# A change to a kernel

A Trainium2 kernel in Tile. Each change is traced through the code before it is run; then its result is given, and at the end why.

## The inputs

From the reference program:

~~~python
D_MODEL = 1024
BATCH = 1
SEQ = 1024
DEPTH = 2
N_HEADS = 16
HEAD_DIM = D_MODEL // N_HEADS
HD = N_HEADS * HEAD_DIM
ROT_DIM = HEAD_DIM // 4
ROPE_THETA = 500000.0
Q_BLOCK = 128
N_KV_GROUPS = 2
HEADS_PER_GROUP = N_HEADS // N_KV_GROUPS
CMP_LEN = 32
CMP_STRIDE = 16
CMP_HIDDEN = 256
SLC_LEN = 64
SLC_TOPK = 16
WIN = 512
D_FF = 2816
CONV_W = 3
N_A_LAYERS = (DEPTH + 1) // 2
N_B_LAYERS = DEPTH // 2
RMS_EPS = 1e-6
NEG = -1e30
FORCED_SCORE = 1e6
FORGET_BIAS = 3.0
kernel_name = "yoco_fox_nsa_convffn"
_drawn_inputs = setup_inputs
def setup_inputs(seed: int = 0) -> dict:
    key = jax.random.key(seed)
    ks = jax.random.split(key, 32)
    f32 = jnp.float32
    nrm = lambda k, shape, s: jax.random.normal(k, shape, f32) * s
    gain = lambda k, shape: 1.0 + 0.02 * jax.random.normal(k, shape, f32)
    D, F, G = D_MODEL, D_FF, N_KV_GROUPS
    return {
        "x": jax.random.normal(ks[0], (BATCH, SEQ, D), f32),
        "positions": jnp.broadcast_to(jnp.arange(SEQ, dtype=jnp.int32), (BATCH, SEQ)),
        "a_norm": gain(ks[1], (N_A_LAYERS, D)),
        "a_w_in": nrm(ks[2], (N_A_LAYERS, D, 3 * HD + N_HEADS), D ** -0.5),
        "a_b_f": FORGET_BIAS + 0.1 * jax.random.normal(ks[3], (N_A_LAYERS, N_HEADS), f32),
        "a_q_gain": gain(ks[4], (N_A_LAYERS, HEAD_DIM)),
        "a_k_gain": gain(ks[5], (N_A_LAYERS, HEAD_DIM)),
        "a_w_out": nrm(ks[6], (N_A_LAYERS, HD, D), HD ** -0.5),
        "kv_norm": gain(ks[7], (D,)),
        "kv_w": nrm(ks[8], (D, 6 * G * HEAD_DIM), D ** -0.5),
        "kc_pe": nrm(ks[9], (CMP_LEN, HEAD_DIM), 0.02),
        "vc_pe": nrm(ks[10], (CMP_LEN, HEAD_DIM), 0.02),
        "kc_w1": nrm(ks[11], (CMP_LEN * HEAD_DIM, CMP_HIDDEN), (CMP_LEN * HEAD_DIM) ** -0.5),
        "kc_w2": nrm(ks[12], (CMP_HIDDEN, HEAD_DIM), CMP_HIDDEN ** -0.5),
        "vc_w1": nrm(ks[13], (CMP_LEN * HEAD_DIM, CMP_HIDDEN), (CMP_LEN * HEAD_DIM) ** -0.5),
        "vc_w2": nrm(ks[14], (CMP_HIDDEN, HEAD_DIM), CMP_HIDDEN ** -0.5),
        "kc_gain": gain(ks[15], (HEAD_DIM,)),
        "ks_gain": gain(ks[16], (HEAD_DIM,)),
        "kw_gain": gain(ks[17], (HEAD_DIM,)),
        "b_norm": gain(ks[18], (N_B_LAYERS, D)),
        "b_w_in": nrm(ks[19], (N_B_LAYERS, D, HD + 3 * N_HEADS), D ** -0.5),
        "b_b_gate": nrm(ks[20], (N_B_LAYERS, 3 * N_HEADS), 0.01),
        "b_q_gain": gain(ks[21], (N_B_LAYERS, HEAD_DIM)),
        "b_w_out": nrm(ks[22], (N_B_LAYERS, HD, D), HD ** -0.5),
        "f_norm": gain(ks[23], (DEPTH, D)),
        "f_w_up": nrm(ks[24], (DEPTH, D, 2 * F), D ** -0.5),
        "f_conv_w": nrm(ks[25], (DEPTH, CONV_W, 2 * F), CONV_W ** -0.5),
        "f_conv_b": nrm(ks[26], (DEPTH, 2 * F), 0.01),
        "f_w_down": nrm(ks[27], (DEPTH, F, D), F ** -0.5),
    }
def setup_inputs(seed=0):
    import zlib
    import numpy as np
    out = dict(_drawn_inputs(seed))
    spreads = {}
    factors = {'a_norm': 4.803,
     'a_q_gain': 8.0,
     'a_k_gain': 8.0,
     'kv_norm': 8.0,
     'kc_pe': 8.0,
     'vc_pe': 58.699,
     'kc_gain': 8.0,
     'ks_gain': 8.0,
     'kw_gain': 8.0,
     'b_norm': 8.0,
     'b_b_gate': 59.015,
     'b_q_gain': 8.0,
     'f_norm': 2.794,
     'f_conv_b': 5.599}
    for name, (base, spread) in spreads.items():
        noise = np.random.default_rng([zlib.crc32(name.encode()), seed]).standard_normal(out[name].shape)
        drawn = base * np.exp(spread * noise) if base else spread * noise
        out[name] = __import__('jax').numpy.asarray(drawn.astype(out[name].dtype))
    for name, factor in factors.items():
        out[name] = (out[name] * factor).astype(out[name].dtype)
    return out
~~~

## The kernel

This version passes the check below. Parts that the changes do not touch are left out, as marked.

~~~python
# ... lines 1 to 3 stand in the diff
from concourse import mybir
FT = mybir.dt.float32
FR = mybir.dt.float32r
BF = mybir.dt.bfloat16
I32 = mybir.dt.int32
AF = mybir.ActivationFunctionType
OP = mybir.AluOpType
AX = mybir.AxisListType
PSUM = bass.MemoryType.PSUM
DRAM = bass.MemoryType.DRAM
P = 128
T = 1024
D = 1024
NT = T // P
ND = D // P
H = 16
HD = 64
G = 2
F = 2816
# ... lines 23 to 25 left out
NCMP = (T - 32) // 16 + 1
ROPE_INV = [1.0, 0.1939227432012558, 0.03760603070259094, 0.007292664609849453, 0.0014142135623842478,
            0.00027424818836152554, 5.3182957344688475e-05, 1.0313385246263351e-05]
LOG1P = [1.0, -0.49999889731407166, 0.33329665660858154, -0.24951167404651642, 0.19661018252372742,
         -0.15263274312019348, 0.10532950609922409, -0.05626952648162842, 0.019487686455249786,
         -0.0031639994122087955]
C1, C2, C3 = 6.28125, 0.0019350051879882812, 3.0199159819e-7
MAGIC = 12582912.0
PI = 3.1415925
# ... lines 35 to 40 stand in the diff
    def __init__(self, tc, A):
        self.tc, self.nc, self.A = tc, tc.nc, A
    def pool(self, name, bufs=1, side=None, space=None):
        kw = {"space": space} if space is not None else {}
        if space is not DRAM:
            kw["reuse_waits"] = "tile"
        return self.tc.tile_pool(name=name, bufs=bufs, side=side, **kw)
    def mm3(self, out, a, b, start, stop):
        mm = self.nc.tensor.matmul
        mm(out, a[0], b[0], start=start, stop=False)
        mm(out, a[0], b[1], start=False, stop=False)
        mm(out, a[1], b[0], start=False, stop=stop)
    def split(self, src, hi, lo, lo_eng=None):
        nc = self.nc
        nc.scalar.copy(hi, src)
        (lo_eng or nc.vector).tensor_tensor(lo, src, f32(hi), op=OP.subtract)
    def pcopy(self, out, src):
        self.nc.gpsimd.tensor_scalar(out, src, 1.0, 0.0, op0=OP.mult, op1=OP.add)
    def rstd(self, pool, ss, n, inv, p=P):
# ... lines 60 to 64 left out
        nc.vector.tensor_scalar(v, ss, inv, EPS, op0=OP.mult, op1=OP.add)
# ... lines 66 to 69 left out
        nc.vector.tensor_scalar(t, t, -0.5, 1.5, op0=OP.mult, op1=OP.add)
        nc.vector.tensor_mul(r, y, t)
        return r
    def consts(self, cp, tp, pp):
# ... lines 74 to 76 left out
        self.ident = cp.tile([P, P], FT, name="ident")
        nc.vector.tensor_scalar(self.ident, io, 0.0, None, op0=OP.is_equal)
        self.identb = cp.tile([P, P], BF, name="identb")
        nc.vector.tensor_scalar(self.identb, io, 0.0, None, op0=OP.is_equal)
# ... lines 81 to 87 left out
        self.mask_c = cp.tile([P, nb], BF, name="mask_c")
        nc.vector.tensor_scalar(self.mask_c, io[:, :nb], 0.0, NEG, op0=OP.is_gt, op1=OP.mult)
    def exp_tables(self, after):
        with self.tc.issue_after(after.ins):
            self.nc.scalar.preload_act_table_set("natural_log_exp_and_others")
    def zeros(self, cp):
        nc = self.nc
        self.one = cp.tile([P, 1], FT, name="one")
        nc.vector.memset(self.one, 1.0)
        self.gain_q = cp.tile([P, 1], FT, name="gain_q")
        self.zero = cp.tile([P, 1], FT, name="zero")
        nc.vector.memset(self.zero, 0.0)
    def bcast(self, pool, ap, n, name):
        t = pool.tile([P, n], FT, name=name)
        self.nc.sync.dma_start(t, ap[None, :].to_broadcast([P, n]))
# ... lines 103 to 107 left out
        ps = pp.tile([P, 512], FT, name="ps_t", tag="ps_t")
# ... lines 109 to 114 left out
        return [p.tile(shape, FR, name=f"{name}_{x}", tag=f"w{tag}_{x}") for x in "hl"]
    def wraw(self, shape):
        return self.wp.tile(shape, FT, name="w_raw", tag="w_raw")
    def wblock(self, lp, parts, engines=None):
# ... lines 119 to 121 left out
        for c in range(4):
# ... lines 123 to 125 left out
            for src, c0, m, g in parts:
# ... lines 127 to 129 left out
                for k in range(2 if g is not None else 0):
                    gc = g[:, 2 * c + k:2 * c + k + 1]
# ... lines 132 to 143 left out
    def norm_T(self, sp, pp, src, i, xT, gain=None, tag="nt_xg", bufs=2, wide=False):
        nc = self.nc
        xg = sp.tile([P, D], FT, name="nt_xg", tag=tag, bufs=bufs)
        ss = sp.tile([P, 1], FT, name="nt_ss", bufs=2)
        nc.scalar.activation(xg, src, AF.Square, accum_out=ss)
# ... lines 149 to 154 left out
    def T_split(self, pp, xg, xT, i, wide=False):
        nc = self.nc
        n = 8 if wide else 4
        for c in range(0, 8, n):
            if wide:
                ps = pp.tile([P, T], FT, name="ps_u", tag="ps_u").rearrange("p (k t) -> p k t", t=P)
            else:
                ps = pp.tile([P, 512], FT, name="ps_t", tag="ps_t").rearrange("p (k t) -> p k t", t=P)
            for k in range(n):
                nc.tensor.transpose(ps[:, k], xg[:, (c + k) * P:(c + k + 1) * P], self.ident)
            self.split(ps, xT[0][:, c:c + n, i * P:(i + 1) * P], xT[1][:, c:c + n, i * P:(i + 1) * P])
    def fox_in(self, xT, qT, kT, vS, extras):
        nc, A = self.nc, self.A
        w_in = A["a_w_in"][0]
        with self.pool("fi_s", 2) as sp, self.pool("fi_w", 3) as wp, \
# ... lines 170 to 179 left out
            def gate():
# ... lines 181 to 189 left out
                    ps = pm.tile([P, 512], FT, name="ps_m")
# ... lines 191 to 221 left out
                ps = pp.tile([P, 4, P], FT, name="ps_t", tag="ps_t")
# ... lines 223 to 235 left out
            def finish(kind, half, i, ps):
# ... lines 237 to 242 left out
                nc.scalar.copy(v[:, :, :HD], p3)
                nc.vector.tensor_tensor(v[:, :, HD:], p3, f32(v[:, :, :HD]), op=OP.subtract)
# ... lines 245 to 248 left out
            for n, b in enumerate(order):
                wt = self.wblock(wp, [(w_in, b * 512, 512, None)])
                kind, half = divmod(b, 2)
                if n == 0:
                    self.norm_T(sp, pp, x0, 0, xT, gain, "big", 5)
                for i in range(NT):
                    if n == 0 and i + 1 < NT:
                        self.norm_T(sp, pp, x_tile(i + 1), i + 1, xT, gain, "big", 5)
                    ps = pm.tile([P, 512], FT, name="ps_m")
# ... lines 258 to 261 left out
                if n == 1:
                    gate()
                if n == 2:
                    extras(sp, pp)
            if todo:
                todo()
    def head_norm(self, sp, ps, o, n):
        nc = self.nc
        nc.scalar.activation(o, ps, AF.Square)
        ss = sp.tile([P, n], FT, name="hn_ss")
        nc.vector.tensor_reduce(ss, o, axis=AX.X, op=OP.add)
        r = self.rstd(sp, ss, n, 1.0 / HD)
        nc.vector.tensor_tensor(o, ps, r[:, :, None].to_broadcast([P, n, HD]), op=OP.mult)
    def attn_pools(self, es, tbufs):
        en = es.enter_context
        self.ap_p = en(self.pool("at_p", 2))
        self.ap_t = en(self.pool("at_t", tbufs))
        self.ap_o = en(self.pool("at_o", 2))
        self.ap_f = en(self.pool("at_f", 1))
        self.ps_s = en(self.pool("at_ps", 2, space=PSUM))
        self.ps_t = en(self.pool("at_pt", 3, space=PSUM))
        self.ps_v = en(self.pool("at_pv", 1, space=PSUM))
        self.tick, self.due, self.fillers = 0, [], []
    def later(self, n, fn):
        self.due.append((self.tick + n, fn))
    def step(self):
        self.tick += 1
        while True:
            k = next((k for k, d in enumerate(self.due) if d[0] <= self.tick), None)
            if k is None:
                break
            self.due.pop(k)[1]()
        if self.tick % self.every == 0:
            self.fill()
    def fill(self):
        while self.fillers:
            try:
                next(self.fillers[0])
# ... lines 300 to 327 stand in the diff
        for r, b in enumerate(blocks):
            nc.tensor.transpose(ps[:, r * P:(r + 1) * P], b, self.ident)
        ph = self.ap_t.tile([P, 512], FR, name="ph")
        pl = self.ap_t.tile([P, 512], FR, name="pl")
        self.split(ps[:, :n], ph[:, :n], pl[:, :n])
        def product():
# ... lines 334 to 339 stand in the diff
        def pv():
            if not box:
# ... lines 342 to 372 stand in the diff
        for t in self.qbs:
            self.pcopy(t[HD:66, :], self.one[HD:66, :].to_broadcast([2, 512]))
        self.loaded = 0
    def fox_load(self, qT, kT, vS, h, g):
        nc, hp = self.nc, self.hp
        p, a = divmod(h, 2)
        n = 512 * (g + 1)
        qa = hp.tile([P, 512], FR, name="qa")
        ka = hp.tile([P, T], FR, name="ka")
        kb = hp.tile([66, T], FR, name="kb")
# ... lines 383 to 385 left out
        ql = slice(512 * g, 512 * (g + 1))
        ld = nc.sync.dma_start
        ld(f32(qa), qT[p, a, :, ql])
# ... lines 389 to 393 left out
        return qa, qb, ka, kb, v
    def fox_attn(self, qT, kT, vS, o_dram, wo_steps, early):
        nc = self.nc
        wo_steps = list(wo_steps)
        with ExitStack() as es:
            self.attn_pools(es, 4)
# ... lines 400 to 407 stand in the diff
                    n = (i + 1) * P
                    ps = self.ps_s.tile([P, T], FT, name="ps_s", tag="ps_s")
                    ql = slice(r * P, (r + 1) * P)
                    for lo in range(0, n, 512):
                        cl = slice(lo, min(n, lo + 512))
                        last = cl.stop == n
                        nc.tensor.matmul(ps[:, cl], qa[:, ql], ka[:, cl], start=True, stop=False)
                        nc.tensor.matmul(ps[:, cl], qb[:, ql], kb[:, cl], start=False, stop=not last)
# ... lines 416 to 437 stand in the diff
            def units():
                seq = [(h, g) for g in range(2) for h in range(H)]
                args = (qT, kT, vS)
                nxt = [self.fox_load(*args, *seq[0]), self.fox_load(*args, *seq[1])]
                for n, (h, g) in enumerate(seq):
                    yield unit(h, g, nxt.pop(0))
                    if n + 2 < len(seq):
# ... lines 445 to 451 stand in the diff
        for k in range(8):
            p = self.wp if k < 3 else lp
            tiles.append([p.tile([P, D], FR, name=f"wo_{x}", tag=f"wg_{x}" if k < 3 else f"wo{k}_{x}") for x in "hl"])
        def piece(k):
            r = self.wraw([P, D])
# ... lines 457 to 467 stand in the diff
            ps = pm.tile([P, 512], FT, name="ps_m", tag=mtag)
            for k in range(8):
                self.mm3(ps, (oh[:, k], ol[:, k]), (wo[k][0][:, cl], wo[k][1][:, cl]), k == 0, k == 7)
                if k == 7:
                    sink(ps, cl)
                if k % size == size - 1:
                    yield
    def early_tile(self, i, wo, src, res, h_dram):
        nc = self.nc
        def run():
            x = self.wraw([P, D])
            nc.sync.dma_start(x, res(i))
            def sink(ps, cl):
# ... lines 481 to 493 stand in the diff
        with self.pool("op_s", 2) as sp, self.pool("op_pt", 3, space=PSUM) as pp, self.pool("op_pm", 4, space=PSUM) as pm:
            gain = sp.tile([P, D], FT, name="gain_f", bufs=1)
            nc.sync.dma_start(gain, gain_ap[None, :].to_broadcast([P, D]))
            norms = list(range(NT))
            def norm():
                i = norms.pop(0)
                if i < done:
                    nc.sync.dma_start(h[:, i], h_dram[i])
                self.norm_T(sp, pp, h[:, i], i, xT, gain, bufs=2)
            def tile(i):
# ... lines 504 to 510 stand in the diff
                    next(g)
                if n + 1 < len(gens):
                    next(gens[n + 1])
                if norms[0] < done + n:
                    norm()
                for _ in g:
                    pass
            while norms:
                norm()
    def ffn(self, layer, xT, h, conv, out=None, tail=None):
# ... lines 521 to 524 left out
        with self.pool("ff_w", 3) as wp, self.pool("ff_a", 3) as ap, self.pool("ff_pu", 3, space=PSUM) as pu, \
                self.pool("ff_pd", 2, space=PSUM) as pd:
            def up(f):
                accs = []
                ws = []
                for s in range(2):
                    w = self.wraw([P, ND, P])
                    c0 = s * F + f * P
                    nc.sync.dma_start(w, w_up[:, c0:c0 + P].rearrange("(k p) f -> p k f", p=P))
                    wh, wl = self.wtile(0, None, [P, ND, P], "wu")
                    self.split(w, wh, wl, nc.gpsimd)
                    ws.append((wh, wl, pu.tile([P, T], FT, name="ps_u", tag="ps_u")))
                order = [(s, n) for s in range(2) for n in range(2)]
                if f == 0:
                    order.sort(key=lambda x: x[1])
                for s, n in order:
                    wh, wl, ps = ws[s]
                    cl = slice(n * 512, (n + 1) * 512)
                    for k in range(ND):
                        self.mm3(ps[:, cl], (wh[:, k], wl[:, k]), (xT[0][:, k, cl], xT[1][:, k, cl]), k == 0, k == ND - 1)
# ... lines 545 to 547 left out
                    acc = ap.tile([P, T], FT, name="acc", tag="acc", bufs=4)
                    nc.scalar.activation(acc, ps, AF.Identity, bias=cb[:, c:c + 1], scale=cw[2][:, c:c + 1])
                    for j, sh in ((1, 1), (0, 2)):
                        nc.vector.scalar_tensor_tensor(acc[:, sh:], ps[:, :T - sh], cw[j][:, c:c + 1], acc[:, sh:],
                                                       op0=OP.mult, op1=OP.add)
                    accs.append(acc)
# ... lines 554 to 556 left out
                gh = ap.tile([P, T], FR, name="gh")
                gl = ap.tile([P, T], FR, name="gl")
                self.split(ga, gh, gl)
# ... lines 560 to 563 left out
                self.split(w, wh, wl, nc.gpsimd)
                return (gh, gl), (wh, wl)
            def down(ch, last):
                for i in range(NT):
                    tl = slice(i * P, (i + 1) * P)
                    for c in range(2):
                        cl = slice(c * 512, (c + 1) * 512)
                        ps = pd.tile([P, 512], FT, name="ps_d")
                        for n, (g, w) in enumerate(ch):
                            self.mm3(ps, (g[0][:, tl], g[1][:, tl]), (w[0][:, cl], w[1][:, cl]), n == 0, n == len(ch) - 1)
# ... lines 574 to 588 left out
    def conv_params(self, cp, tp, pp, layer):
        A = self.A
# ... lines 591 to 599 left out
        ps = pp.tile([P, 512], FT, name="ps_t", tag="ps_t")
# ... lines 601 to 630 left out
    def rope_sin(self):
        self.rope = self.turns
        for t in self.turns:
            with self.tc.issue_after(self.silu.ins):
                last = self.nc.scalar.activation(t, t, AF.Sin)
        self.exp_tables(last)
    def rotate(self, sp, x, i, n, p=P, turn=None):
# ... lines 638 to 649 left out
    def head_norm_p(self, sp, ps, o, n, gain, p):
        nc = self.nc
        nc.scalar.activation(o, ps, AF.Square)
        ss = sp.tile([P, n], FT, name=f"hn_ss{n}")[:p]
        nc.vector.tensor_reduce(ss, o, axis=AX.X, op=OP.add)
# ... lines 655 to 658 left out
    def nsa_in(self, h_done, xT, kv, q_dram):
        nc, A = self.nc, self.A
        kv_w, w_in = A["kv_w"], A["b_w_in"][0]
        with self.pool("ni_c", 1) as cc, self.pool("ni_w", 2) as wp, self.pool("ni_s", 2) as sp, \
# ... lines 663 to 674 left out
            R = {c: cc.tile([P, 2 * T], FT, name=f"R_{c}") for c in ("kc", "vc")}
            def product(i, wt):
                ps = pm.tile([P, 512], FT, name="ps_m")
                self.wproduct(ps, xT, i, wt)
                return ps
            def split_k(src, br, i):
                tl = slice(i * P, (i + 1) * P)
                ps = pt.tile([P, 512], FT, name="ps_t", tag="ps_t")
                nc.tensor.transpose(ps[:, :P], src, self.ident)
                for g in range(G):
                    rows = slice(g * HD, (g + 1) * HD)
# ... lines 686 to 690 left out
            def split_v(ps, br, i):
                v = kv["v"][br]
                src = ps.rearrange("p (g d) -> p g d", d=HD)
# ... lines 694 to 707 left out
            for i in range(NT):
# ... lines 709 to 716 left out
                def turn(i, raw):
                    pr = pt.tile([P, 2, P], FT, name="ps_t", tag="ps_t")
                    for c in range(2):
                        nc.tensor.transpose(pr[:, c], raw[:, c * P:(c + 1) * P], self.ident)
                    for c, n in enumerate(("kc", "vc")):
                        for g in range(G):
                            rows = slice(g * HD, (g + 1) * HD)
                            t0 = g * T + i * P
# ... lines 725 to 742 left out
            for m, (t, x) in enumerate(((1, 0), (0, 1), (1, 1), (0, 0))):
                src = self.rope[t][:, :NT]
# ... lines 745 to 757 left out
                spill(q, i, b, pt.tile([P, 4, P], FT, name="ps_t", tag="ps_t"),
                      *(sp.tile([P, 4, P], FR, name=f"sp_{x}", bufs=1) for x in "hl"))
            def spill_later(q, i, b):
                four = lambda t: t.rearrange("p (r t) -> p r t", t=P)
                spill(q, i, b, four(self.ps_t.tile([P, 512], FT, name="ps_t", tag="ps_t")),
                      *(four(self.ap_t.tile([P, 512], FR, name=n)) for n in ("ph", "pl")))
                yield
            spills = []
            for b in range(2):
                wq = self.wblock(wp, [(w_in, b * 512, 512, g_b)])
                for n, i in enumerate(ORDER):
# ... lines 769 to 774 left out
                    last = b == 1 and n >= NT - LATE
# ... lines 776 to 790 left out
    def compress_steps(self, kv, sp, wp, cc, pt, pc, pe, R, gain):
        nc, A = self.nc, self.A
        M = 127
        nets = []
        st = {}
        for c in ("kc", "vc"):
            w1, w2 = A[f"{c}_w1"], A[f"{c}_w2"]
            def prep(m4, c=c, w1=w1):
# ... lines 799 to 801 left out
                self.split(w, wh, wl, nc.gpsimd)
                bh = sp.tile([P, 4, P], FR, name="b_h", tag="b_h", bufs=1)
                bl = sp.tile([P, 4, P], FR, name="b_l", tag="b_l", bufs=1)
                for k in range(4):
                    m = 4 * m4 + k
                    src = R[c][:, 2 * m:2 * m + 16 * (M - 1) + 1:16]
                    nc.scalar.activation(bh[:, k, :M], src, AF.Identity, bias=pe[c][:, m:m + 1])
                    nc.vector.scalar_tensor_tensor(bl[:, k, :M], src, pe[c][:, m:m + 1], f32(bh[:, k, :M]),
                                                   op0=OP.add, op1=OP.subtract)
                st[c, m4] = wh, wl, bh, bl
            def first(m4, c=c):
# ... lines 813 to 815 left out
                for k in range(4):
                    m = 4 * m4 + k
                    self.mm3(st[c][:M], (bh[:, k, :M], bl[:, k, :M]), (wh[:, k], wl[:, k]), m == 0, m == 15)
            def gelu(c=c):
# ... lines 820 to 822 left out
                nc.scalar.copy(y, ps)
                nc.vector.tensor_tensor(u, y, y, op=OP.mult)
                nc.vector.tensor_scalar(u, u, 0.044715, 1.0, op0=OP.mult, op1=OP.add)
# ... lines 826 to 828 left out
                nc.vector.tensor_scalar(u, u, 1.0, None, op0=OP.add)
                nc.vector.reciprocal(u, u)
                nc.vector.tensor_tensor(y, y, u, op=OP.mult)
                st[c, "y"] = y
            def turn_y(c=c, w2=w2):
                y = st[c, "y"]
                pr = pt.tile([P, 2, P], FT, name="ps_t", tag="ps_t")
                for k in range(2):
                    nc.tensor.transpose(pr[:, k, :M], y[:, k * P:(k + 1) * P], self.ident[:M, :M])
                yh = sp.tile([P, 2, P], FR, name="y_h", tag="b_h", bufs=1)
                yl = sp.tile([P, 2, P], FR, name="y_l", tag="b_l", bufs=1)
                self.split(pr[:, :, :M], yh[:, :, :M], yl[:, :, :M])
# ... lines 841 to 844 left out
                self.split(w, wh, wl)
                st[c, "o"] = yh, yl, wh, wl
            def second(c=c):
                yh, yl, wh, wl = st[c, "o"]
                po = pc.tile([P, 256], FT, name="ps_c")
                for k in range(2):
                    self.mm3(po[:M, :HD], (yh[:, k, :M], yl[:, k, :M]), (wh[:, k], wl[:, k]), k == 0, k == 1)
                if c == "kc":
                    kn = sp.tile([P, 1, HD], FT, name="kc_n", bufs=1)
                    self.head_norm_p(sp, po[:M, None, :HD], kn[:M], 1, gain[:M, None, :], M)
                    self.rotate(sp, kn[:M], NT, 1, M)
# ... lines 856 to 869 stand in the diff
            ps = pt.tile([P, 512], FT, name="ps_t", tag="ps_t")
            nc.tensor.transpose(ps[:HD, :M], kn[:M, 0, :], self.ident[:M, :M])
            kh, kl = kv["kc"]
            self.pcopy(kh[:, P - 1:], self.zero)
            self.pcopy(kl[:, P - 1:], self.zero)
            nc.scalar.copy(kh[:HD, :M], ps[:HD, :M])
            nc.vector.tensor_tensor(kl[:HD, :M], ps[:HD, :M], f32(kh[:HD, :M]), op=OP.subtract)
            self.pcopy(kh[HD:, :M], f32(kh[:HD, :M]))
            self.pcopy(kl[HD:, :M], f32(kl[:HD, :M]))
        def chain(*fs):
            return lambda: [f() for f in fs]
        part = lambda f, m: lambda: f(m)
        (p0, f0, g0, t0, s0), (p1, f1, g1, t1, s1) = nets
        return [part(p0, 0), *[chain(part(f0, m), part(p0, m + 1)) for m in range(3)], chain(part(f0, 3), g0), t0, s0,
                part(p1, 0), chain(keys, part(f1, 0), part(p1, 1)), *[chain(part(f1, m), part(p1, m + 1)) for m in (1, 2)],
                chain(part(f1, 3), g1), t1, s1]
    def nsa_attn(self, kv, q_dram, wo_steps, early, spills):
        nc = self.nc
        wo_steps = list(wo_steps)
        with ExitStack() as es:
            qp = es.enter_context(self.pool("na_q", 2))
            self.attn_pools(es, 3)
            self.fillers += spills
            gate = kv["gate"]
            def load(i, g):
# ... lines 895 to 907 stand in the diff
                def row(r):
                    hq = qa[:, 4 * b + r, :]
                    ps = self.ps_s.tile([P, 2, 512], FT, name="ps_s", tag="ps_s")
                    pt = pr[r] = self.ap_p.tile([P, T if br == 0 else 640], FT, name=f"pt{br}", bufs=4)
                    for x, (lo, hi) in enumerate(zip(cut[:-1], cut[1:])):
                        w = hi - lo
                        cl = slice(j0 * P + lo, j0 * P + hi)
                        first, last = edge and lo == 0, hi == n
                        nc.tensor.matmul(ps[:, x, :w], hq, kh[:, cl], start=True, stop=False)
                        nc.tensor.matmul(ps[:, x, :w], hq, kl[:, cl], start=False, stop=not (first or last))
                        if first:
                            nc.tensor.matmul(ps[:, x, :P], self.identb, self.mask_e, start=False, stop=True)
                        if last:
                            nc.tensor.matmul(ps[:, x, w - P:w], self.identb, self.mask_d, start=False, stop=True)
                    if len(cut) == 2:
                        src, dst = ps[:, 0, :n], pt[:, :n]
                    elif br:
# ... lines 925 to 946 stand in the diff
                    kh, kl = kv["kc"]
                    c0 = 8 * (NT - 1 - i)
                    mask_c = self.mask_c[:, c0:c0 + HD]
                    nc.tensor.matmul(ps, self.identb, mask_c[:, None, :].to_broadcast([P, 8, HD]), start=True, stop=False)
                    cl = slice(g * HD, (g + 1) * HD)
                    for r in range(8):
                        hq = qa[:, r, :]
                        nc.tensor.matmul(ps[:, r], hq, kh[:, cl], start=False, stop=False)
                        nc.tensor.matmul(ps[:, r], hq, kl[:, cl], start=False, stop=r == 7)
# ... lines 956 to 987 stand in the diff
                nxt = load(*seq[0])
# ... lines 989 to 1009 stand in the diff
        A, nc = self.A, self.nc
        with self.pool("const", 1) as cp, self.pool("dram", 1, space=DRAM) as dp, self.pool("w", 3) as self.wp:
# ... lines 1012 to 1018 stand in the diff
            def extras(sp, pp):
                self.rope_tables(cp, sp, pp)
                conv.extend(self.conv_params(cp, sp, pp, l) for l in range(2))
                col = lambda ap, k, name: self.columns(cp, sp, pp, ap, k, name)
                self.kv_cols = (col(A["kv_norm"], ND, "g_kv"), col(A["b_norm"][0], ND, "g_b"),
                                {c: col(A[f"{c}_pe"].rearrange("l d -> (l d)"), 16, f"pe_{c}") for c in ("kc", "vc")})
            heads, x_pool, h_pool, wo_pool = (ExitStack() for _ in range(4))
# ... lines 1026 to 1030 left out
            self.fox_in([xp.tile([P, ND, T], FR, name=f"xT{n}") for n in range(2)], qT, kT, vS, extras)
            x_pool.close()
            res = lambda i: A["x"][0, i * P:(i + 1) * P, :]
            wo, steps = self.wout_tiles(wo_pool.enter_context(self.pool("wo_a", 1)), A["a_w_out"][0])
            early = [self.early_tile(i, wo, self.from_dram(o_dram, i, lambda: self.ap_f), res, h_dram[0]) for i in range(4)]
            self.fox_attn(qT, kT, vS, o_dram, steps, early)
# ... lines 1037 to 1039 left out
            xT = [xp.tile([P, ND, T], FR, name=f"xT{n}") for n in range(2)]
            h = hp.tile([P, NT, D], FT, name="h")
            self.out_rest(wo, o_dram, res, h_dram[0], 4, h, A["f_norm"][0], xT)
            wo_pool.close()
            def tail(i, sp, pp):
# ... lines 1045 to 1047 left out
                if i:
                    self.norm_T(sp, pp, h[:, i - 1], i - 1, xT, None, "acc", 4, True)
                if i == NT - 1:
                    self.norm_T(sp, pp, h[:, i], i, xT, None, "acc", 4, True)
            self.ffn(0, xT, h, conv[0], None, tail)
            h_pool.close()
            with self.pool("kv", 1) as kp:
                kv = self.kv_tiles(kp)
                spills = self.nsa_in(None, xT, kv, q_dram)
                x_pool.close()
                wo, steps = self.wout_tiles(wo_pool.enter_context(self.pool("wo_b", 1, side="right")), A["b_w_out"][0])
                res = lambda i: h_dram[1][i]
                early = lambda i, o: self.early_tile(i, wo, lambda: o, res, h_dram[2])
                self.nsa_attn(kv, q_dram, steps, early, spills)
            with self.pool("xt_b", 1) as xp, self.pool("h_b", 1) as hp:
                xT = [xp.tile([P, ND, T], FR, name=f"xT{n}") for n in range(2)]
                h = hp.tile([P, NT, D], FT, name="h")
                self.out_rest(wo, None, res, h_dram[2], NT, h, A["f_norm"][1], xT)
# ... lines 1066 to 1070 left out
def kernel(**inputs):
    import numpy as np
    import concourse.bacc as bacc
    import concourse.tile as tile
    from concourse.bass_utils import run_bass_kernel_spmd
# ... lines 1076 to 1086 left out
~~~

## The check

Each version is built for the chip and then run in the instruction-level simulator with its race detector on. The run must end, and the outputs must be finite and agree with the reference within bounds. A version can fail by a data race, a semaphore race, a deadlock, NaN or inf, wrong values, a read of memory that it has not written, or a refusal by the build. The simulator fills memory that was never written with NaN and refuses most reads of bytes that still belong to an earlier tile. Tile gives a tile its slot at its first write; tiles of one tag take their slots in the order in which the code first writes them, while other ready work may be reordered; a deadlock over slots is found when the kernel is built.

## Change 1, to the kernel above

~~~diff
--- before.py
+++ after.py
@@ -1,3 +1,4 @@
+import heapq
 import math
 from contextlib import ExitStack
 import concourse.bass as bass
@@ -35,6 +36,8 @@
 LATE = 2
 ORDER = [7, 6, 5, 4, 3, 2, 1, 0]
 EVERY = 2
+FEVERY = 5
+LAG = 3
 def f32(ap):
     return ap.bitcast(FT)
 class Trunk:
@@ -300,28 +303,38 @@
                 return
             except StopIteration:
                 self.fillers.pop(0)
-    def pipeline(self, units, every):
+    def pipeline(self, units, every, lag):
         self.every = every
-        prev = []
-        for rows, steps in units:
-            ev = [((n + 0.5) / len(rows), 0, f) for n, f in enumerate(rows)]
-            ev += [((n + 0.5) / len(prev), 1, f) for n, f in enumerate(prev)]
-            for _, _, f in sorted(ev, key=lambda e: e[:2]):
-                f()
+        queue = []
+        def run(until):
+            while queue and (until is None or queue[0][0] < until):
+                heapq.heappop(queue)[-1]()
                 self.step()
-            prev = steps
-        for f in prev:
-            f()
-            self.step()
+        count = 0
+        for u, (rows, steps) in enumerate(units):
+            run(u)
+            back = min(lag / (len(rows) + len(steps)), 0.6)
+            for t0, fs in ((u, rows), (u + 1 + back, steps)):
+                for n, f in enumerate(fs):
+                    heapq.heappush(queue, (t0 + (n + 0.5) / len(fs), count, f))
+                    count += 1
+        run(None)
         while self.due:
             self.step()
         while self.fillers:
             self.fill()
-    def softmax_row(self, src, dst, nm, ss):
+    def softmax_row(self, src, dst, nm, ss, rs, gate=None):
         nc = self.nc
         nc.vector.tensor_reduce(nm, src, axis=AX.XY if len(src.shape) == 3 else AX.X, op=OP.max, negate=True)
         self.later(1, lambda: nc.scalar.activation(dst, src, AF.Exp, bias=nm, accum_out=ss))
-    def key_step(self, blocks, v, pv, c0, first, last):
+        def norm():
+            nc.vector.reciprocal(rs, ss)
+            if gate is None:
+                nc.gpsimd.tensor_scalar(dst, dst, rs, None, op0=OP.mult)
+            else:
+                nc.gpsimd.tensor_scalar(dst, dst, rs, gate, op0=OP.mult, op1=OP.mult)
+        self.later(2, norm)
+    def key_step(self, blocks, v, pv, c0, first, last, then=None):
         nc = self.nc
         n = len(blocks) * P
         ps = self.ps_t.tile([P, 512], FT, name="ps_t", tag="ps_t")
@@ -334,6 +347,8 @@
             out = pv()[:, c0:c0 + n]
             nc.tensor.matmul(out, v, ph[:, :n], start=first, stop=False)
             nc.tensor.matmul(out, v, pl[:, :n], start=False, stop=last)
+            if then:
+                then()
         self.later(2, product)
     def new_pv(self):
         box = []
@@ -342,31 +357,10 @@
                 box.append(self.ps_v.tile([P, 512], FT, name="pv"))
             return box[0]
         return pv
-    def natural(self, pv, use):
-        nc = self.nc
-        def evac():
-            ov = self.ap_o.tile([P, 512], FT, name="ov")
-            nc.scalar.copy(ov, pv())
-            def back():
-                ps = self.ps_t.tile([P, 512], FT, name="ps_t", tag="ps_t").rearrange("p (r q) -> p r q", q=P)
-                for r in range(4):
-                    nc.tensor.transpose(ps[:, r], ov[:, r * P:(r + 1) * P], self.ident)
-                use(ps)
-            self.later(1, back)
-        self.later(3, evac)
-    def joined(self, ps, ss, gate, out):
-        nc = self.nc
-        t = self.ap_o.tile([P, 4, HD], FT, name="ot")
-        nc.scalar.copy(t, ps[:, :, HD:])
-        after = nc.vector.tensor_tensor(t, ps[:, :, :HD], t, op=OP.add)
-        rs = self.ap_o.tile([P, 4], FT, name="rs")
-        with self.tc.issue_after(after.ins):
-            nc.vector.reciprocal(rs, ss)
-            if gate is not None:
-                nc.vector.tensor_tensor(rs, rs, gate, op=OP.mult)
-        out = t if out is None else out
-        nc.gpsimd.tensor_tensor(out, t, rs[:, :, None].to_broadcast([P, 4, HD]), op=OP.mult)
-        return out
+    def join(self, out, pv, a):
+        own, other = slice(a * HD, (a + 1) * HD), slice((1 - a) * HD, (2 - a) * HD)
+        self.nc.scalar.copy(out[own], pv[other])
+        self.nc.vector.tensor_tensor(out[own], pv[own], out[own], op=OP.add)
     def fox_heads(self, p):
         self.hp = p
         self.qbs = [p.tile([66, 512], FR, name=f"qb{n}", bufs=1) for n in range(3)]
@@ -400,8 +394,8 @@
             outs = {}
             def unit(h, g, hd):
                 qa, qb, ka, kb, v = hd
-                ss = self.ap_o.tile([P, 4], FT, name="ss", bufs=4)
-                nm = self.ap_o.tile([P, 4], FT, name="nm", bufs=4)
+                p, a = divmod(h, 2)
+                nm, ss, rs = (self.ap_o.tile([P, 4], FT, name=n, bufs=4) for n in ("nm", "ss", "rs"))
                 pr = [None] * 4
                 def row(r):
                     i = 4 * g + r
@@ -416,22 +410,21 @@
                         if last:
                             nc.tensor.matmul(ps[:, n - P:n], self.identb, self.mask_d, start=False, stop=True)
                     pr[r] = self.ap_p.tile([P, (5 + r) * P], FT, name=f"pt{r}")
-                    self.softmax_row(ps[:, :n], pr[r][:, :n], nm[:, r:r + 1], ss[:, r:r + 1])
+                    c = slice(r, r + 1)
+                    self.softmax_row(ps[:, :n], pr[r][:, :n], nm[:, c], ss[:, c], rs[:, c])
                 pv = self.new_pv()
                 nj = 4 * g + 4
                 def key(j):
                     r0 = max(0, j - 4 * g)
                     self.key_step([pr[r][:, j * P:(j + 1) * P] for r in range(r0, 4)], v[:, j, :], pv, r0 * P, j == 0, j == nj - 1)
                     if j == nj - 1:
-                        self.natural(pv, use)
-                def use(ps):
-                    p, a = divmod(h, 2)
+                        self.later(3, evac)
+                def evac():
                     if a == 0:
-                        outs[g] = self.ap_o.tile([P, 4, P], FT, name="oo")
-                    o = outs[g]
-                    self.joined(ps, ss, None, o[:, :, a * HD:(a + 1) * HD])
+                        outs[g] = self.ap_o.tile([P, 512], FT, name="oo")
+                    self.join(outs[g], pv(), a)
                     if a == 1:
-                        nc.sync.dma_start(o_dram[p, g * 512:(g + 1) * 512, :].rearrange("(r t) d -> t r d", t=P), o)
+                        nc.sync.dma_start(o_dram[p, :, g * 512:(g + 1) * 512], outs[g])
                     if h == H - 1 and g == 0:
                         self.fillers += early
                 return [lambda r=r: row(r) for r in range(4)], [lambda j=j: key(j) for j in range(nj)]
@@ -445,7 +438,7 @@
                         nxt.append(self.fox_load(*args, *seq[n + 2]))
                     if n >= 6 and wo_steps:
                         wo_steps.pop(0)()
-            self.pipeline(units(), 5)
+            self.pipeline(units(), FEVERY, LAG)
     def wout_tiles(self, lp, w):
         nc = self.nc
         tiles = []
@@ -457,11 +450,8 @@
             nc.sync.dma_start(r, w[k * P:(k + 1) * P, :])
             self.split(r, *tiles[k], nc.gpsimd)
         return tiles, [lambda k=k: piece(k) for k in range(8)]
-    def out_tile(self, wo, src, sp, pp, pm, sink, size=2, mtag="ps_t"):
-        o = src()
-        oh = sp.tile([P, 8, P], FR, name="oh")
-        ol = sp.tile([P, 8, P], FR, name="ol")
-        self.T_split(pp, o, (oh, ol), 0)
+    def out_tile(self, wo, src, pm, sink, size=2, mtag="ps_t"):
+        oh, ol = src()
         yield
         for c in range(2):
             cl = slice(c * 512, (c + 1) * 512)
@@ -481,13 +471,16 @@
                 nc.vector.tensor_tensor(x[:, cl], ps, x[:, cl], op=OP.add)
                 if cl.stop == D:
                     nc.sync.dma_start(h_dram[i], x)
-            yield from self.out_tile(wo, src, self.ap_f, self.ps_t, self.ps_t, sink)
+            yield from self.out_tile(wo, src, self.ps_t, sink)
         return run()
     def from_dram(self, o_dram, i, sp):
         def src():
-            o = sp().tile([P, 8, P], FT, name="o_in", tag="nt_xg")
-            self.nc.sync.dma_start(o, o_dram[:, i * P:(i + 1) * P, :].rearrange("a t d -> t a d"))
-            return o.rearrange("p a d -> p (a d)")
+            p = sp()
+            o = p.tile([P, 8, P], FT, name="o_in", tag="nt_xg")
+            self.nc.sync.dma_start(o, o_dram[:, :, i * P:(i + 1) * P].rearrange("a p t -> p a t"))
+            oh, ol = (p.tile([P, 8, P], FR, name=f"o{x}") for x in "hl")
+            self.split(o, oh, ol)
+            return oh, ol
         return src
     def out_rest(self, wo, o_dram, res, h_dram, done, h, gain_ap, xT):
         nc = self.nc
@@ -504,7 +497,7 @@
                 nc.sync.dma_start(h[:, i], res(i))
                 def sink(ps, cl):
                     nc.vector.tensor_tensor(h[:, i, cl], ps, h[:, i, cl], op=OP.add)
-                return self.out_tile(wo, self.from_dram(o_dram, i, lambda: sp), sp, pp, pm, sink, 8, "ps_m")
+                return self.out_tile(wo, self.from_dram(o_dram, i, lambda: sp), pm, sink, 8, "ps_m")
             gens = [tile(i) for i in range(done, NT)]
             for n, g in enumerate(gens):
                 if n == 0:
@@ -856,14 +849,13 @@
                     st["kn"] = kn
                 else:
                     for g in range(G):
-                        vh, vl = kv["vc"][g]
-                        self.pcopy(vh, self.zero.to_broadcast([P, P]))
-                        self.pcopy(vl, self.zero.to_broadcast([P, P]))
+                        v = kv["vc"][g]
+                        self.pcopy(v, self.zero.to_broadcast([P, P]))
                         src = po[g * HD:g * HD + NCMP, :HD]
                         for a in range(2):
-                            rows, cols = slice(a * HD, a * HD + NCMP), slice(a * HD, (a + 1) * HD)
-                            nc.scalar.copy(vh[rows, cols], src)
-                            nc.vector.tensor_tensor(vl[rows, cols], src, f32(vh[rows, cols]), op=OP.subtract)
+                            rows = slice(a * HD, a * HD + NCMP)
+                            nc.scalar.copy(v[rows, :HD], src)
+                            nc.vector.tensor_tensor(v[rows, HD:], src, f32(v[rows, :HD]), op=OP.subtract)
             nets.append((prep, first, gelu, turn_y, second))
         def keys():
             kn = st["kn"]
@@ -895,13 +887,12 @@
                 qa = qp.tile([P, 8, P], FR, name="qa")
                 nc.sync.dma_start(f32(qa), q_dram[i, g].rearrange("x d h t -> (x d) h t"))
                 return qa
-            def unit(i, g, b, br, qa, o):
+            def unit(i, g, b, br, qa, pv, o, cmp):
                 j0 = max(0, i - 4) if br else 0
                 n = (i + 1 - j0) * P
                 kh, kl = kv["k"][br][g]
                 v = kv["v"][br]
-                ss = self.ap_o.tile([P, 4], FT, name="ss", bufs=4)
-                nm = self.ap_o.tile([P, 4], FT, name="nm", bufs=4)
+                nm, ss, rs = (self.ap_o.tile([P, 4], FT, name=m, bufs=4) for m in ("nm", "ss", "rs"))
                 edge = br and i >= 4
                 cut = [0, n] if n <= 512 else [0, n // 2, n] if br else [0, 512, n]
                 pr = [None] * 4
@@ -925,22 +916,34 @@
                         src, dst = ps[:, :, :n // 2], pt[:, :n].rearrange("p (x w) -> p x w", x=2)
                     else:
                         src, dst = ps.rearrange("p x w -> p (x w)")[:, :n], pt[:, :n]
-                    self.softmax_row(src, dst, nm[:, r:r + 1], ss[:, r:r + 1])
-                pv = self.new_pv()
+                    c = slice(r, r + 1)
+                    gc = (1 + br) * H + 8 * g + 4 * b + r
+                    self.softmax_row(src, dst, nm[:, c], ss[:, c], rs[:, c], gate[:, i, gc:gc + 1])
+                def compressed():
+                    ph, pl = cmp
+                    out = pv().rearrange("p (r a q) -> p r a q", a=2, q=P)
+                    for a in range(2):
+                        rows = slice(a * HD, (a + 1) * HD)
+                        for t in (ph, pl):
+                            nc.tensor.matmul(out[:, :, a], kv["vc"][g][rows], t[rows, 2 * b:2 * b + 2, :], start=False, stop=False)
                 def key(j):
                     c = (j - j0) * P
-                    self.key_step([pr[r][:, c:c + P] for r in range(4)], v[:, j, g, :], pv, 0, j == j0, j == i)
-                    if j == i:
-                        self.natural(pv, use)
-                def use(ps):
-                    gc = (1 + br) * H + 8 * g + 4 * b
-                    oc = o[:, 8 * g + 4 * b:8 * g + 4 * b + 4, :]
-                    t = self.joined(ps, ss, gate[:, i, gc:gc + 4], None)
-                    nc.gpsimd.tensor_tensor(oc, oc, t, op=OP.add)
-                    if (g, b, br) == (1, 1, 1):
-                        self.fillers.append(early(i, o.rearrange("p h d -> p (h d)")))
+                    self.key_step([pr[r][:, c:c + P] for r in range(4)], v[:, j, g, :], pv, 0, (br, j) == (0, 0), br == 1 and j == i,
+                                  compressed if (br, j) == (0, 0) else None)
+                    if br and j == i:
+                        self.later(3, evac)
+                def evac():
+                    t = self.ap_o.tile([P, 2, P], FT, name="ot")
+                    ps = pv().rearrange("p (r a q) -> p r a q", a=2, q=P)
+                    for a in range(2):
+                        self.join(t, ps[:, :, a], a)
+                    pairs = slice(4 * g + 2 * b, 4 * g + 2 * b + 2)
+                    self.pcopy(o[0][:, pairs], t)
+                    nc.gpsimd.tensor_tensor(o[1][:, pairs], t, f32(o[0][:, pairs]), op=OP.subtract)
+                    if (g, b) == (1, 1):
+                        self.fillers.append(early(i, o))
                 return [lambda r=r: row(r) for r in range(4)], [lambda j=j: key(j) for j in range(j0, i + 1)]
-            def cmp_unit(i, g, qa, o):
+            def cmp_unit(i, g, qa, cmp):
                 box = {}
                 def row():
                     ps = self.ps_s.tile([P, 2, 512], FT, name="ps_s", tag="ps_s")[:, 0].rearrange("p (r k) -> p r k", k=HD)
@@ -956,32 +959,27 @@
                     nm = self.ap_o.tile([P, 8], FT, name="nmc")
                     nc.vector.tensor_reduce(nm, ps, axis=AX.X, op=OP.max)
                     e = box["e"] = self.ap_o.tile([P, 8, HD], FT, name="ec", bufs=1)
-                    nc.vector.tensor_tensor(e, ps, nm[:, :, None].to_broadcast([P, 8, HD]), op=OP.subtract)
-                    def rest():
+                    wide = [P, 8, HD]
+                    nc.vector.tensor_tensor(e, ps, nm[:, :, None].to_broadcast(wide), op=OP.subtract)
+                    def exp():
                         nc.scalar.activation(e, e, AF.Exp)
                         if i == 0:
-                            nc.vector.scalar_tensor_tensor(e, mask_c[:, None, :].to_broadcast([P, 8, HD]), 0.0, e,
-                                                           op0=OP.is_equal, op1=OP.mult)
-                    self.later(1, rest)
+                            nc.vector.scalar_tensor_tensor(e, mask_c[:, None, :].to_broadcast(wide), 0.0, e, op0=OP.is_equal, op1=OP.mult)
+                    def norm():
+                        sc = self.ap_o.tile([P, 8], FT, name="sc")
+                        nc.vector.tensor_reduce(sc, e, axis=AX.X, op=OP.add)
+                        nc.vector.tensor_scalar(sc, sc, 1.0, None, op0=OP.max)
+                        nc.vector.reciprocal(sc, sc)
+                        nc.vector.tensor_tensor(sc, sc, gate[:, i, 8 * g:8 * g + 8], op=OP.mult)
+                        nc.gpsimd.tensor_tensor(e, e, sc[:, :, None].to_broadcast(wide), op=OP.mult)
+                    self.later(1, exp)
+                    self.later(2, norm)
                 def key():
                     e = box["e"]
-                    ps = self.ps_t.tile([P, 512], FT, name="ps_t", tag="ps_t")
+                    ps = self.ps_t.tile([P, 512], FT, name="ps_t", tag="ps_t").rearrange("p (r q) -> p r q", q=P)
                     for r in range(4):
-                        nc.tensor.transpose(ps[:, r * P:(r + 1) * P], e[:, 2 * r:2 * r + 2, :].rearrange("p a d -> p (a d)"), self.ident)
-                    ph = self.ap_t.tile([P, 512], FR, name="ph")
-                    pl = self.ap_t.tile([P, 512], FR, name="pl")
-                    self.split(ps, ph, pl)
-                    sc = self.ap_o.tile([P, 8], FT, name="sc")
-                    nc.vector.tensor_reduce(sc, e, axis=AX.X, op=OP.add)
-                    nc.vector.tensor_scalar(sc, sc, 1.0, None, op0=OP.max)
-                    nc.vector.reciprocal(sc, sc)
-                    nc.vector.tensor_tensor(sc, sc, gate[:, i, 8 * g:8 * g + 8], op=OP.mult)
-                    self.later(2, lambda: self.mm3(pv(), kv["vc"][g], (ph, pl), True, True))
-                    def use(ps):
-                        nc.vector.tensor_tensor(o[:, 8 * g:8 * g + 8, :], ps.rearrange("p r (a d) -> p (r a) d", d=HD),
-                                                sc[:, :, None].to_broadcast([P, 8, HD]), op=OP.mult)
-                    self.natural(pv, use)
-                pv = self.new_pv()
+                        nc.tensor.transpose(ps[:, r], e[:, 2 * r:2 * r + 2, :].rearrange("p a d -> p (a d)"), self.ident)
+                    self.split(ps, *cmp)
                 return [row], [key]
             def units():
                 seq = [(i, g) for i in ORDER for g in range(G)]
@@ -989,21 +987,23 @@
                 for n, (i, g) in enumerate(seq):
                     qa = nxt
                     if g == 0:
-                        o = self.ap_o.tile([P, H, HD], FT, name="o_n")
-                    yield cmp_unit(i, g, qa, o)
+                        o = [self.ap_o.tile([P, 8, P], FR, name=f"o_{x}") for x in "hl"]
+                    cmp = [self.ap_o.tile([P, 4, P], FR, name=f"c_{x}", bufs=1) for x in "hl"]
+                    yield cmp_unit(i, g, qa, cmp)
                     if n + 1 < len(seq):
                         nxt = load(*seq[n + 1])
                     for b in range(2):
+                        pv = self.new_pv()
                         for br in range(2):
-                            yield unit(i, g, b, br, qa, o)
+                            yield unit(i, g, b, br, qa, pv, o, cmp)
                         for _ in wo_steps[:2]:
                             wo_steps.pop(0)()
-            self.pipeline(units(), EVERY)
+            self.pipeline(units(), EVERY, LAG)
     def kv_tiles(self, p):
         kv = {"k": [[[p.tile([P, T], FR, name=f"k{br}{g}{x}") for x in "hl"] for g in range(G)] for br in range(2)]}
         kv["v"] = [p.tile([P, NT, G, P], FR, name=f"v{br}") for br in range(2)]
         kv["kc"] = [p.tile([P, P], FR, name=f"kc{x}") for x in "hl"]
-        kv["vc"] = [[p.tile([P, P], FR, name=f"vc{g}{x}") for x in "hl"] for g in range(G)]
+        kv["vc"] = [p.tile([P, P], FR, name=f"vc{g}") for g in range(G)]
         kv["gate"] = p.tile([P, NT, 3 * H], FT, name="gate")
         return kv
     def build(self, out):
@@ -1012,7 +1012,7 @@
             qT = dp.tile([8, 2, 2 * HD, T], FT, name="s_q")
             kT = dp.tile([8, 2, 2 * HD + 2, T], FT, name="s_k")
             vS = dp.tile([T, H, P], FT, name="s_v")
-            o_dram = dp.tile([8, T, P], FT, name="s_o")
+            o_dram = dp.tile([8, P, T], FT, name="s_o")
             q_dram = dp.tile([NT, G, 2, HD, 8, P], FT, name="s_qb")
             h_dram = [dp.tile([NT, P, D], FT, name=f"s_h{n}") for n in range(3)]
             conv = []
~~~

### Trace

1. The hunks in order.
- `import heapq`, `FEVERY = 5`, `LAG = 3`: constants.
- `pipeline`: heap order, rows at u, keys at u+1+`back`.
- `softmax_row`: new `norm` two ticks later, scaling `dst` in place on GpSimd.
- `key_step`: a `then` hook after the products.
- `natural` and `joined` removed; `join` adds the partition halves of `pv`.
- Fox `unit`: `rs` (bufs 4), `evac`, `oo` [P,512], `o_dram` as [8,P,T].
- `out_tile`, `from_dram`: no transpose, split into `oh`, `ol`.
- `vc`: one [P,P] tile per group, hi and lo in column halves.
- NSA `unit`: one `pv` per (i,g,b) over both branches, `compressed`, `evac`, tags `ot`, `o_h`, `o_l`.
- `cmp_unit`: normalised before the transpose into `c_h`, `c_l` (bufs 1).

2. Is `norm` emitted before the key that transposes `pr`? Row 3 of unit u stands at u+0.875.
- Fox g=0: `back`=3/8. Key 0 is at u+1.5, with rows u+1.125 and u+1.375 and older keys in between, so two ticks pass.
- Fox g=1: `back`=0.25. Key 0 is at u+1.3125; between lie row u+1.125 and keys of u-1 up to u+1.19.
- Last fox unit, no next rows: previous keys at 0.9375, 1.0625 and 1.1875 supply the ticks.
- Last NSA unit (i=0, one key at u+2.1): row 3's own step is tick 1, and the previous unit's key at u+1.1 is tick 2, which fires `norm` before the key.
- cmp row at u+0.5, key at u+2.1: four rows between.

`exp` is queued before `norm` and due earlier. The order holds in each case.

3. The `pt` slots. Fox tag `pt{r}` has 2 slots. Unit u+2 writes `pt0` one tick after row u+2.125.
- g=1: keys of u run to u+2.19. Block r=0 is read only for `r0`=0, j≤4, the last at u+1.81. `pt3` is rewritten after u+2.875.
- g=0: keys at u+1.5, 1.75, 2.0, 2.25. `pt0` is read by key 0, `pt1` until 1.75, `pt2` until 2.0.

NSA `pt{br}` has 4 slots, and the same branch returns at u+2 or u+3. For i=7, br=0, b=0, `back`=0.25 and the last key is at u+2.1875, reading all four. The row of u+2 at 2.125 is emitted first. Its step makes tick T, and `later(1)` was registered at T-1, so the Exp is due at T and fires in that very step. The Exp that first writes the fifth `pt0` tile is therefore written before key 7 of unit u.

4. Does that close a cycle? The Exp on ScalarE needs a `pt0` slot, freed once the transposes of key 7 (TensorE) have read `pr[0]`. Those transposes need a `ps_t` slot (3 slots), freed by the splits of earlier keys. Keys up to 2.0625 precede the Exp in code, so their splits do not wait on it. Key 7's own `nc.scalar.copy` comes after the Exp, but the slot release needs only the transposes. On TensorE the row's matmuls precede the transposes and need a `ps_s` slot, freed by Exps of unit u+1 rows, which are earlier. No cycle forms here.

5. A harder case, i=1 or 0: `back`=min(3/6, 0.6)=0.5 for i=1, br=0, with keys at u+1.75 and u+2.25. For i=0 `back`=0.6 and the single key is at u+2.1, before row u+2.125. For i=3, `back`=0.375 and the last key is at 2.25; only row 2.125 precedes it. In every case exactly one Exp is written early, as in step 4. Its `norm` comes a tick later on VectorE and GpSimd, and the transposes need neither.

6. The single `pv` slot. The next `pv` is first written in a product two ticks after its key 0; `evac` is due three ticks after the last key.
- Fox g=1: last key L at 2.1875, next unit's key 0 at 2.3125, the very next event. `evac` is registered at tick t, due t+3. The next product is registered at t+1, also due t+3. `evac` stands first in `due`, so it is written first. The last product of L is due t+2.
- NSA: the unit after (b=0, br=1) is (b=1, br=0). For i=0 the keys lie 1.0 apart. For i=7: br=1 has 5 keys, `back`=1/3, last at 2.233; next first at 2.3125. The tie resolves the same way.
- br=0 to br=1 for i=7: last key 2.1875, next first 2+0.333+0.1, in order.

`pv()` in `evac` returns its own box, so no wrong tile is read.

7. PSUM flags. Fox key 0 has `r0`=0 and covers 512 columns with `start`; later keys add into columns from `r0*P`. In NSA only (0,0) starts; `compressed` and br=1 add with `start=False`, and `stop` comes at br=1, j=i. `compressed` issues matmuls from rows 0:64 and rows 64:128 into one bank: `out[:, :, a]` from `kv["vc"][g][rows]`. These have K=64 at start partitions 0 and 64, so they are different row tiles, with M=128 over all quadrants. The Trainium skill, "PSUM — Partial Sum Buffer", states that different row tiles must not access one bank at once and that software must synchronise them. Two TensorE instructions get queue order only. The a=0 pair (bank columns 0:128, 256:384) is followed directly by the a=1 pair (128:256, 384:512) in the same bank of `at_pv`, with disjoint bytes and no instruction of another engine between. Nothing orders them. This is a bank conflict on every (i,g,b), first at i=7, g=0, b=0.

8. `cmp` with bufs 1. The cmp key at u+2.1 writes it; `compressed` of b=1 (unit u+3) reads near u+4.3 to u+5.1 plus two ticks. The next cmp key stands at u+7.1, well after. The first read, unit u+1 key 0, is at u+2.3125 or later, after the write. The reference is closed by `self.split(ps, *cmp)`.

9. `join` operands. `nc.scalar.copy(out[own], pv[other])` moves 64 partitions between starts 64 and 0; the removed `vc` code and its replacement copy across halves likewise on ScalarE, but the Trainium skill does not say this is refused. The add has one PSUM and one SBUF input on the same partitions. In the changed lines GpSimd touches only SBUF: `pt`, `rs`, `gate`, `e`, `sc`, `t`, `o`, and `v` and `zero` in the `vc` code. `rs` and `gate` are both fp32 pointer scalars.

10. Layouts. `oo` rows hold (a,d), columns tokens; `from_dram` reads [p,a,t], matching `wo[k]` rows. NSA head 4b+2r+a maps to pair 4g+2b+r, half a; the compressed transposes put head 2r+a on rows a*64, matching `t[rows, 2b:2b+2]`. `vc` rows 63 and 127 are zeroed by `pcopy`. The gate index `gc` includes r. `o` has 2 slots, and both halves of `t` are written before `pcopy`.

11. Space. `at_o` gains `c_h`, `c_l` (4 KiB), `o_h`/`o_l` (8 KiB over `o_n`), and loses `ov` (4 KiB); `kv` loses 1 KiB. The total cannot be formed from the printed lines.

12. Weighing. Emission order, slots and layouts close. The open fault is step 7: row tiles 0 and 64 writing one PSUM bank without a wait, present on every schedule of the NSA phase. A refusal at build, for space or for these matmuls, would come earlier but is not shown by the printed lines. The forecast is a PSUM bank conflict reported as a data race.

Verdict before the run: it fails with a data race (chance of passing: 30 in 100).

### Result

The version failed with a data race.

~~~text
PsumBankConflict: PSUM bank conflict (core 0): PE WRITE(pv_14909) and the earlier PE WRITE(pv_14909) both use PSUM bank 7, partitions 0-31, and nothing orders them: the earlier instruction is PE instruction #7754 and engine PE is only synchronized with PE instructions through #7744. PSUM collision: two Tensor Engine matmuls from different row tiles (stationary operands at SBUF partitions 0 and 64, tiling mode 64x128) write the same PSUM bank quadrant (partitions 0-127 and 0-127) without ordering. The PE array runs different row tiles of one tiling mode concurrently; on trn2 this is NRT error 1004 (PSUM_COLLISION) at 4 or more fp32 columns per matmul and silently wrong sums at 1-2 columns.
Prior Instruction I-14913 :  PE Matmult out=[dt.float32@pv_14909_set:[[512, 128], [256, 2], [1, 128]]] in=[dt.float32r@c_l_14753_set:[[512, 64], [1, 256]], dt.float32r@vc0_12008_set:[[128, 64], [1, 128]]] start_tensor_calc=False stop_tensor_calc=False tile_size=(64, 128) tile_position=(0, 0) 
Current Instruction I-14914 :  PE Matmult out=[dt.float32@pv_14909_set+128:[[512, 128], [256, 2], [1, 128]]] in=[dt.float32r@c_h_14752_set+32768:[[512, 64], [1, 256]], dt.float32r@vc0_12008_set+8192:[[128, 64], [1, 128]]] start_tensor_calc=False stop_tensor_calc=False tile_size=(64, 128) tile_position=(64, 0) 
~~~

## Trying a fix

Step 7 found it: the message's `c_l` matmul at tile position (0, 0) and `c_h` matmul at (64, 0) both write `pv_14909`, bank 7. The halves of `vc0` need separate stationaries, each zero-padded to 128 rows, so that every `compressed` matmul spans all row groups.

~~~diff
--- before.py
+++ after.py
@@ -850,8 +850,8 @@
                 else:
                     for g in range(G):
-                        v = kv["vc"][g]
-                        self.pcopy(v, self.zero.to_broadcast([P, P]))
                         src = po[g * HD:g * HD + NCMP, :HD]
                         for a in range(2):
+                            v = kv["vc"][g][a]
+                            self.pcopy(v, self.zero.to_broadcast([P, P]))
                             rows = slice(a * HD, a * HD + NCMP)
                             nc.scalar.copy(v[rows, :HD], src)
@@ -924,7 +924,6 @@
                     out = pv().rearrange("p (r a q) -> p r a q", a=2, q=P)
                     for a in range(2):
-                        rows = slice(a * HD, (a + 1) * HD)
                         for t in (ph, pl):
-                            nc.tensor.matmul(out[:, :, a], kv["vc"][g][rows], t[rows, 2 * b:2 * b + 2, :], start=False, stop=False)
+                            nc.tensor.matmul(out[:, :, a], kv["vc"][g][a], t[:, 2 * b:2 * b + 2, :], start=False, stop=False)
                 def key(j):
                     c = (j - j0) * P
@@ -1004,5 +1003,5 @@
         kv["v"] = [p.tile([P, NT, G, P], FR, name=f"v{br}") for br in range(2)]
         kv["kc"] = [p.tile([P, P], FR, name=f"kc{x}") for x in "hl"]
-        kv["vc"] = [p.tile([P, P], FR, name=f"vc{g}") for g in range(G)]
+        kv["vc"] = [[p.tile([P, P], FR, name=f"vc{g}{a}") for a in range(2)] for g in range(G)]
         kv["gate"] = p.tile([P, NT, 3 * H], FT, name="gate")
         return kv
~~~

All four matmuls of `compressed` now have K=128 and start at partition 0, like the key products around them. The other half of each moving tile meets zeros, and `split` writes all of `c_h` and `c_l`, so no NaN enters. The two added tiles cost 1 KiB per partition in `kv`, returning it to its size before the change. The main remaining risks are the unprinted space total and a later fault in `nsa_attn` that the early stop hid. Chance of passing: 80 in 100.

The patched version passed the check.

The run confirms that the padded stationaries build, fit and end the conflict, with values within bounds; the patched version was not run on a chip. It cures the fault: `compressed` no longer uses row tiles, and no wait is added. It gives up the 1 KiB saved in `kv` and the half-height contraction; the rest of the change stands. The printed code shows no second place that slices a contraction this way.

## Why change 1 failed

The rule comes from the Trainium skill, "PSUM — Partial Sum Buffer": different row tiles may not access one bank at once, and software must order them. Disjoint columns do not lift it, and a chip would be harmed too, since each of these matmuls is wider than the width at which the error was measured. Before the change `vh` and `vl` were zero outside their blocks and `mm3` contracted over all 128 rows, so no row tiles arose.

The trace in hindsight. Step 7 decided it, by the real cause.

The false words are in step 5: "In every case exactly one Exp is written early". For i=0 the key at u+2.1 precedes row u+2.125, so none is early; `pt0` returns at u+2 only after b=0.

The list in step 11 is not complete: `rs` goes from 2 slots to 4, and the NSA phase no longer takes `oh` and `ol` (8 KiB) from `at_f`.

The build accepted space, slots and `join` operands. The patched version keeps the schedule and, apart from `vc`, the layouts, and it passed, which supports steps 2 to 6, but for the false words of step 5, and steps 8 and 10, in the simulator only.

To carry over. When a change slices the contraction so that matmuls run in different row tiles (here 64 partitions at starts 0 and 64), check whether those matmuls write the same PSUM bank with no wait between them; disjoint columns do not protect them. Zero-padding the stationary operand to 128 rows, with the moving operand taken whole, removes the row tiles; the moving rows that meet the zeros must hold finite values.
